# A change to a kernel

A Trainium2 kernel in Tile. Each change is traced through the code before it is run; then its result is given, and at the end why.

## The inputs

From the reference program:

~~~python
D_MODEL = 1024
BATCH = 1
SEQ = 256
DEPTH = 1
D_MIX = D_MODEL
D_SSM = D_MIX // 2
D_ATTN = D_MIX - D_SSM
SSM_GROUP = 16
N_SSM_GROUPS = D_SSM // SSM_GROUP
SSM_STATE = 64
DT_MIN = 1e-3
DT_MAX = 1e-1
HEAD_DIM = 64
N_HEADS = D_ATTN // HEAD_DIM
MOBA_BLOCK = 256
MOBA_TOPK = 3
Q_CHUNK = 16
D_FF = -(-8 * D_MODEL // (3 * 256)) * 256
RMS_EPS = 1e-6
kernel_name = "hybrid_s5_moba_block"
_first_inputs = setup_inputs
_narrow_inputs = setup_inputs
~~~

The reference program's inputs, by name, type and shape:

~~~text
x: float32 [1, 256, 1024]
g_pre_mix: float32 [1, 1024]
w_in: float32 [1, 1024, 2048]
ssm_a_re: float32 [1, 32, 64]
ssm_a_im: float32 [1, 32, 64]
ssm_log_dt: float32 [1, 32]
ssm_b_re: float32 [1, 32, 64, 16]
ssm_b_im: float32 [1, 32, 64, 16]
ssm_c_re: float32 [1, 32, 16, 64]
ssm_c_im: float32 [1, 32, 16, 64]
ssm_d: float32 [1, 32, 16]
w_glu: float32 [1, 512, 512]
b_glu: float32 [1, 512]
g_ssm_out: float32 [1, 512]
g_attn_out: float32 [1, 512]
w_out: float32 [1, 1024, 1024]
g_post_mix: float32 [1, 1024]
g_pre_ffn: float32 [1, 1024]
w_gate: float32 [1, 1024, 2816]
w_up: float32 [1, 1024, 2816]
w_down: float32 [1, 2816, 1024]
g_post_ffn: float32 [1, 1024]
~~~

## The kernel

This version passes the check below. Parts that the changes do not touch are left out, as marked.

~~~python
import math
from contextlib import ExitStack
import concourse.bass as bass
import concourse.tile as tile
from concourse import mybir
from concourse.masks import make_identity
from concourse._compat import with_exitstack
F32 = mybir.dt.float32
F32R = mybir.dt.float32r
I32 = mybir.dt.int32
AF = mybir.ActivationFunctionType
ALU = mybir.AluOpType
P = 128
D = 1024
DH = 512
S = 256
NT = 2
NK = D // P
# ... lines 19 to 21 left out
GP = 16
HG = GP // 2
T4 = 4
NC = S // T4
EPS = 1e-6
RND = 12582912.0
NEG = -1.0e30
N_LATE = 6
N_HELD = 2
# ... lines 31 to 42 stand in the diff
def _split_const(v, bits):
    parts = []
    for b in bits:
        q = 2.0 ** (b - math.floor(math.log2(abs(v))) - 1)
        parts.append(math.floor(v * q) / q)
# ... lines 48 to 59 left out
):
    nc = tc.nc
    const = ctx.enter_context(tc.tile_pool(name="const", bufs=1))
    act = ctx.enter_context(tc.tile_pool(name="act", bufs=1))
    work = ctx.enter_context(tc.tile_pool(name="work", bufs=2))
    small = ctx.enter_context(tc.tile_pool(name="small", bufs=2))
    psum = ctx.enter_context(tc.tile_pool(name="psum", bufs=8, space=bass.MemoryType.PSUM))
    ring = ctx.enter_context(tc.tile_pool(name="ring", bufs=1))
    mixer = ExitStack()
    attn = ctx.enter_context(tc.tile_pool(name="attn", bufs=1))
    ssm = mixer.enter_context(tc.tile_pool(name="ssm", bufs=1))
    engines = {"a": nc.scalar, "v": nc.vector, "p": nc.gpsimd}
    def on(key, usual):
        return engines[ENG.get(key, usual)]
    def cp(key, out, in_, usual="a"):
        e = engines.get(key) or on(key, usual)
        e.copy(out=out, in_=in_) if e is nc.scalar else e.tensor_copy(out=out, in_=in_)
    def scaled(key, out, in_, s, usual="a"):
        if on(key, usual) is nc.scalar:
            nc.scalar.activation(out=out, in_=in_, func=AF.Copy, scale=s)
        else:
            ts(out, in_, s, ALU.mult)
    def bank(name):
        return psum.tile([P, 512], F32, name=name, tag="b")
    def junk():
        return junk_pool[0].tile([P, DH], F32, name="junk", tag="k2" if junk_pool[0] is work else "junk",
                                 bufs=4 if junk_pool[0] is work else 1)
# ... lines 87 to 89 left out
    def k4(name, shape, dt=F32):
        return attn.tile(list(shape), dt, name=name, tag="k4", bufs=9)
    def tt(out, a, b, op, eng=None):
        return (eng or nc.vector).tensor_tensor(out=out, in0=a, in1=b, op=op)
    def stt(out, a, s, b, op0, op1):
        return nc.vector.scalar_tensor_tensor(out=out, in0=a, scalar=s, in1=b, op0=op0, op1=op1)
    def ts(out, a, s1, op0, s2=None, op1=ALU.bypass, eng=None):
        return (eng or nc.vector).tensor_scalar(out=out, in0=a, scalar1=s1, scalar2=s2, op0=op0, op1=op1)
    tiled = lambda w: w[0].rearrange("(kt p) n -> p kt n", p=P)
    w_in_v, w_glu_v, w_out_v, w_gate_v, w_up_v, w_down_v = map(tiled, (w_in, w_glu, w_out, w_gate, w_up, w_down))
    pieces = []
    for sec in (0, 1, 2, 3):
        for hk in range(2):
            pieces.append((w_in_v[:, 4 * hk:4 * hk + 4, 512 * sec:512 * (sec + 1)], 4))
    GLU = len(pieces)
    pieces.append((w_glu_v, 4))
    for kt in (4, 6, 0, 2):
        pieces.append((w_out_v[:, kt:kt + 2, :], 2))
    FFN = len(pieces)
    for g in range(NG):
        gs = slice(256 * g, 256 * (g + 1))
        pieces.append((w_gate_v[:, :, gs], 8))
        pieces.append((w_up_v[:, :, gs], 8))
        if g:
            pieces += [(w_down_v[:, 2 * d:2 * d + 2, :], 2) for d in ((0, 1) if g == 1 else (g,))]
    def split_out(key, hi, lo, src, eng=None):
        cp(key, hi, src)
# ... lines 117 to 123 stand in the diff
                if i > GLU + 2 and self.late is None:
                    return
                src, nk = pieces[i]
                ks = slice(h * nk // 2, (h + 1) * nk // 2)
                pool, n_raw = (ring, 3) if i < GLU + 3 or (2 * i + h) % 6 < 3 else (self.late, 3)
                raw = pool.tile([P, 1024], F32, name="raw", tag="raw", bufs=n_raw)
                for c, k in self.cuts(len(self.raw), nk // 2):
                    nc.sync.dma_start(out=raw[:, c].rearrange("p (k n) -> p k n", k=len(k)), in_=src[:, ks][:, k[0]:k[-1] + 1])
                self.raw.append(raw)
        def cuts(self, n, nk):
            m = nk if n < N_FINE else 1
            return [(slice(1024 * j // m, 1024 * (j + 1) // m), range(nk * j // m, nk * (j + 1) // m)) for j in range(m)]
        def conv(self, n):
            while self.converted < min(n, 2 * len(pieces)):
                i, h = divmod(self.converted, 2)
# ... lines 139 to 157 stand in the diff
        (ah, al), (bh, bl) = lhs, rhs
        nc.tensor.matmul(out=acc, lhsT=ah, rhs=bh, start=start, stop=False)
        nc.tensor.matmul(out=acc, lhsT=ah, rhs=bl, start=False, stop=False)
        nc.tensor.matmul(out=acc, lhsT=al, rhs=bh, start=False, stop=stop)
    x_v = x[0].rearrange("(t c j) d -> t j c d", t=NT, j=T4)
    out_v = out[0].rearrange("(t c j) d -> t j c d", t=NT, j=T4)
    x_sb = [act.tile([P, D], F32, name=f"x{t}") for t in range(NT)]
# ... lines 165 to 169 left out
    b_nat = ssm.tile([32, 2048], F32, name="b_nat", tag="k8", bufs=3)
    c_nat = ssm.tile([32, 2048], F32, name="c_nat", tag="k8", bufs=3)
# ... lines 172 to 200 left out
    def rsqrt_mean(parts, n, tag, scale=1.0):
        s, v, y, q = (small.tile([P, m], F32, name=nm, tag=tag + nm) for nm, m in (("ss", 2), ("rv", 1), ("ry", 1), ("rq", 1)))
        for i, a in enumerate(parts):
            if on(f"sq{tag}{i}", "a") is nc.scalar:
                nc.scalar.activation(out=junk(), in_=a, func=AF.Square, accum_out=s[:, i:i + 1])
# ... lines 206 to 221 stand in the diff
        ts(d, ident, r, ALU.mult, scale, ALU.mult)
        return d
    def transposed(key, src, t, dst, nkt, gain=None, diag=None):
        cols = slice(P * t, P * (t + 1))
        for k0 in range(0, nkt, 4):
            tp = bank("tp")
            for i in range(4):
                o, a = tp[:, P * i:P * (i + 1)], src[:, P * (k0 + i):P * (k0 + i + 1)]
                if diag is None:
# ... lines 231 to 245 stand in the diff
            tasks[name] = fn(*args)
            return fn
        return add
# ... lines 249 to 268 stand in the diff
        for i in range(N_WARM):
            nc.tensor.matmul(out=wp[:, 0:P], lhsT=ones, rhs=ones, start=True, stop=True)
            yield
    @task("x")
    def load_x():
        for t in range(NT):
            for j in range(T4):
                (nc.scalar if t else nc.sync).dma_start(out=x_sb[t][32 * j:32 * j + 32, :], in_=x_v[t, j])
            yield
    @task("lg")
# ... lines 279 to 281 left out
    @task("lp")
# ... lines 283 to 303 left out
    par = const.tile([P, 80], F32, name="par")
    a_ri = par[:, 0:32].rearrange("p (r g) -> p r g", r=2)
    a_re, a_im, l_dt, d_sk = (par[:, GP * i:GP * (i + 1)] for i in range(4))
    gain_pre, gain_ssm, gain_att = par[:, 64:72], par[:, 72:76], par[:, 76:80]
    id32 = ident[0:32, 0:32]
    @task("z")
    def blanks():
        for i, b in enumerate(blank):
            on(f"z{i}", "p").memset(b, 0.0)
            yield
    @task("par")
    def parameters():
        after("lp")
# ... lines 317 to 321 left out
        nc.vector.tensor_copy(out=par[:, 0:64], in_=gt[:, 0:64])
        yield
    @task("g2")
    def mixer_gains():
        nc.sync.dma_start(out=b_glu_sb, in_=b_glu.broadcast_to([P, DH]))
        nc.sync.dma_start(out=gains2[0:4, :], in_=rows(g_ssm_out))
        nc.sync.dma_start(out=gains2[4:8, :], in_=rows(g_attn_out))
        gt = bank("gt")
        nc.tensor.transpose(out=gt[:, 0:32], in_=gains2, identity=id32)
# ... lines 331 to 357 stand in the diff
    def project_u():
        u_ps.extend(bank("u_ps") for _ in range(NT))
        for hk in range(2):
            w = W.get(hk)
# ... lines 362 to 368 stand in the diff
    @task("r")
# ... lines 370 to 377 stand in the diff
            yield
    def sm(name, n=1, dt=F32, tag=None):
        return ssm.tile([P, GP] if n == 1 else [P, n, GP], dt, name=name, tag=tag or name)
    def exp_exact(out, src):
        a, m, k, r = (sm("exp_" + n) for n in "amkr")
# ... lines 383 to 396 stand in the diff
        tt(q1, a, wide(b[:, 0]), ALU.mult)
        tt(q2, a, wide(b[:, 1]), ALU.mult)
        tt(z[:, :, 0], q1[:, :, 0], q2[:, :, 1], ALU.subtract)
        tt(z[:, :, 1], q1[:, :, 1], q2[:, :, 0], ALU.add)
    dt, mag, ang, ard, rnd, red, ared = (sm(n) for n in ("dt", "mag", "ang", "ard", "rnd", "red", "ared"))
    trig = sm("trig", 2)
    mag4, fr, fh = sm("mag4"), sm("fr"), sm("fh")
    lam = ssm.tile([P, T4, 2, GP], F32, name="lam")
    cf = ssm.tile([P, T4, 2, GP], F32, name="cf")
    lam_in = sm("lam_in", T4)
    a_g, lam_g = sm("a_g", 2), sm("lam_g", 4)
    def regrouped(key, dst, src):
        for g in range(2):
            for a in range(2):
                cp(f"{key}{g}{a}", dst[64 * a:64 * (a + 1), :, g:GP:2], src[64 * g:64 * (g + 1), :, a:GP:2], "v")
    @task("ag")
    def regrouped_a():
        after("par")
        regrouped("ag", a_g, a_ri)
        yield
# ... lines 417 to 461 stand in the diff
    @task("fr")
    def frequencies():
        after("la")
        tt(mag4, mag, mag, ALU.mult)
        ts(fr, red, 0.5 / math.pi, ALU.mult)
        tt(mag4, mag4, mag4, ALU.mult)
        ts(fh, fr, 3072.0, ALU.add, 3072.0, ALU.subtract)
        tt(fr, fr, fh, ALU.subtract)
# ... lines 470 to 472 left out
    @task("bt")
    def transposed_b():
        after("lb")
# ... lines 476 to 481 left out
    @task("ct")
    def transposed_c():
        after("lc z")
# ... lines 485 to 498 stand in the diff
        after("u r")
# ... lines 500 to 505 stand in the diff
    @task("rr")
    def factors_row():
        after("r")
# ... lines 509 to 536 stand in the diff
        t1 = k2("bt", (P, HG // 2, T4, 2, 16))
        shp = [P, T4, HG, 16]
        order = lambda x: x.rearrange("p q j g h -> p j q g h")
        w_r, w_i = (cf[:, :, n, gs].unsqueeze(3).broadcast_to(shp) for n in range(2))
# ... lines 541 to 547 stand in the diff
            tp = bank("tp")
# ... lines 549 to 558 stand in the diff
        kp = bank("kp")
        for i in range(HG // 2):
            g0 = HG * hf + 2 * i
# ... lines 562 to 564 left out
                                 start=(i == 0 and n == 0), stop=(i == HG // 2 - 1 and n == 1))
            yield
        kv = kp[:, 0:32 * HG].rearrange("p (q g a h) -> p g q a h", a=2, g=2, h=16)
# ... lines 568 to 574 stand in the diff
        after("par")
        last = slice(P - 32, P)
        diag_d.append(k2("diag_d", (P, GP, 32))[last])
        tt(diag_d[0], ident[last, last].unsqueeze(1).broadcast_to([32, GP, 32]),
           d_sk[last].unsqueeze(2).broadcast_to([32, GP, 32]), ALU.mult, on("dd", "p"))
        yield
    @task("tf")
    def toeplitz_rest():
        after("dd to0 to1")
        last = slice(P - 32, P)
        tt(toep[last, :, T4 - 1], toep[last, :, T4 - 1], diag_d.pop(), ALU.add, on("tf", "p"))
# ... lines 586 to 588 left out
    qk = ssm.tile([P, 2, 4, S], F32, name="qk", tag="k8", bufs=3)
    def project_t(sec):
        after("xt")
        acc = [bank("qk_ps") for _ in range(2)]
        for hk in range(2):
            w = W.get(2 + 2 * sec + hk)
# ... lines 595 to 611 left out
    def project_v():
        after("xt r")
        v_ps = [bank("v_ps") for _ in range(NT)]
        for hk in range(2):
            w = W.get(6 + hk)
            for t in range(NT):
                for i in range(4):
                    k = 4 * hk + i
                    mm3(v_ps[t], x_pair(k, t), w[i], k == 0, k == NK - 1)
                    yield
        v_sb.append(k4("v_sb", (P, NT, NH, HD)))
        for t in range(NT):
            scaled(f"v{t}", v_sb[0][:, t], v_ps[t].rearrange("p (h d) -> p h d", h=NH), r_tok[t])
# ... lines 625 to 628 left out
    @task("ph")
    def phases():
        after("fr")
        sph = k4("sph", (P, 3, GP, 2, 8))
        sa, sb, sc = (sph[:, i] for i in range(3))
# ... lines 634 to 657 stand in the diff
    def ssm_states(hf):
        after(f"ut bm{hf} ph")
        if not st:
            st.update({n: k4(n, (P, GP, NC)) for n in ("yr", "yi", "t1", "t2")})
        gs = slice(HG * hf, HG * (hf + 1))
        yr, yi, t1, t2 = (st[n][:, gs] for n in ("yr", "yi", "t1", "t2"))
        flat = lambda t: t.rearrange("p g c -> p (g c)")
        sp = [bank("s_ps") for _ in range(2)]
        for i in range(HG):
            for s, bm in zip(sp, (bm_r, bm_i)):
                nc.tensor.matmul(out=s[:, NC * i:NC * (i + 1)], lhsT=bm[:, HG * hf + i],
                                 rhs=u_t[:, :, HG * hf + i, :], start=(i == 0), stop=(i == HG - 1))
            if i % 2:
# ... lines 671 to 693 stand in the diff
        after(f"ss{hf} om tf")
        if not z_act:
            z_act.append(k4("z_act", (P, NT, GP, 32)))
        gs = slice(HG * hf, HG * (hf + 1))
        yp = bank("yp")
        for i in range(HG):
            gp = HG * hf + i
            o = yp[:, NC * i:NC * (i + 1)]
            nc.tensor.matmul(out=o, lhsT=toep[:, gp].rearrange("p i h -> p (i h)"), rhs=u_t[:, :, gp, :],
                             start=(i == 0), stop=False)
            for n, (cm, xx) in enumerate(((cm_r, st["t1"]), (cm_i, st["t2"]))):
                nc.tensor.matmul(out=o[:, 1:], lhsT=cm[:, gp].rearrange("p k g h -> p (k g h)"),
# ... lines 706 to 711 stand in the diff
    mask = const.tile([P, 2 * P], F32, name="mask")
    @task("mk")
    def causal_mask():
# ... lines 715 to 721 left out
    mx = [small.tile([P, NH], F32, name="mx") for _ in range(NT)]
    sums = [small.tile([P, NH], F32, name="sums") for _ in range(NT)]
    sc_sb = {}
    def scores(n, t, h0, nh):
        after("q k mk r")
        nk = P * (t + 1)
        sc = sc_sb[n] = k4("sc", (P, nh, nk))
        sp = [bank("sp") for _ in range(2)]
        for i in range(nh):
            h = h0 + i
            rw = slice(HD * (h % 2), HD * (h % 2 + 1))
            nc.tensor.matmul(out=sp[h % 2][:, nk * (i // 2):nk * (i // 2 + 1)],
                             lhsT=qk[rw, 0, h // 2, P * t:P * (t + 1)], rhs=qk[rw, 1, h // 2, 0:nk],
                             start=(i < 2), stop=(i >= nh - 2))
        yield
        for i in range(nh):
            h = h0 + i
# ... lines 739 to 744 stand in the diff
    def exponents(n, t, h0, nh):
        after(f"sc{n}")
        sc = sc_sb[n]
        for i in range(nh):
# ... lines 749 to 764 stand in the diff
        sc = sc_sb.pop(n)
        if h0 == 0:
            av[t] = bank("av")
        pt = k4("pt", (P, nh, t + 1, P))
        for n in range(2):
            tp = bank("tp")
# ... lines 771 to 776 stand in the diff
            h = h0 + i
            for kt in range(t + 1):
# ... lines 779 to 781 left out
    def attended(t):
        after("wt1 wt2 g2" if t else "wt0 g2")
        nc.vector.reciprocal(out=sums[t], in_=sums[t])
# ... lines 785 to 792 stand in the diff
        y_sb[t] = k2("y")
        nc.vector.transpose(out=y_sb[t], in_=z_act[0][:, t].rearrange("p g c -> p (g c)"))
# ... lines 795 to 802 stand in the diff
        if not w_glu_parts:
            w_glu_parts.extend(W.get(GLU))
# ... lines 805 to 837 stand in the diff
        for g in (g_post_mix, g_pre_ffn, g_post_ffn):
            row = k4("g_row", (P, D))
            nc.sync.dma_start(out=row, in_=g.broadcast_to([P, D]))
            g_rows.append(row)
        yield
    pools = {}
    @task("close")
    def mixer_done():
        after("so0 so1 sc0 sc1 sc2")
        mixer.close()
# ... lines 848 to 873 stand in the diff
            hx.extend([k4("hx", (P, 4, S), F32R) for _ in range(2)] for _ in range(2))
        xg = k4("xg", (P, D))
        halves = [slice(DH * n, DH * (n + 1)) for n in range(2)]
        diag = None
# ... lines 878 to 892 stand in the diff
                mm3(gu[:, S * n:S * (n + 1)], tuple(p[:, P * b:P * (b + 1)] for p in w[k]),
                    tuple(a[:, k % 4] for a in hx[k // 4]), n == 0 and k == 0, n == 1 and k == NK - 1)
    def gate_up_by_token(gu, t, pair):
        for n, w in enumerate(pair):
# ... lines 897 to 902 stand in the diff
        tt(f, f, gu[:, S:], ALU.mult)
        return f
    def parts(f, place=None, eng=None):
        fh, fl = place or (pools["ffn"].tile([P, S], F32R, name=m, tag=m, bufs=4) for m in ("fh", "fl"))
        split_out("fh", fh, fl, f, eng)
        return fh, fl
    def down(f, w, t, first, last, halves=(0, 1)):
        cols = slice(P * t, P * (t + 1))
        for n in halves:
            mm3(acc[t][n], tuple(a[:, cols] for a in f), tuple(p[:, DH * n:DH * (n + 1)] for p in w), first, last)
    first_w, ft = {}, {}
    def first_groups(t, g):
        after(f"hx{t}")
# ... lines 916 to 924 stand in the diff
            nc.tensor.transpose(out=ft[g][:, S * b + P * t:S * b + P * (t + 1)],
                                in_=f[:, P * b:P * (b + 1)], identity=ident)
        yield
    for hf in range(2):
        task(f"bm{hf}", hf)(input_matrices)
        task(f"to{hf}", hf)(toeplitz)
        task(f"ss{hf}", hf)(ssm_states)
        task(f"so{hf}", hf)(ssm_out)
        task("qk"[hf], hf)(project_t)
# ... lines 934 to 937 left out
    for t in range(NT):
        task(f"at{t}", t)(attended)
        task(f"yt{t}", t)(mixer_output)
# ... lines 941 to 947 stand in the diff
    run(ORDER)
    assert finished == set(tasks), set(tasks) - finished
    dbg("mix_hi", mix[0].bitcast(F32)); dbg("mix_lo", mix[1].bitcast(F32))
    dbg("x1", x_sb[0])
    acc = [[bank("f_ps") for _ in range(2)] for _ in range(NT)]
    late = []
    for g in range(2):
        w = W.get(FFN + 4 + g)
        late += [(parts(ft[g][:, S * b:S * (b + 1)]), w[b], g == 0 and b == 0) for b in range(2)]
    for g in range(2, NG):
        W.conv(2 * (FFN + 3 * g + 6))
        wg, wu, wd = (W.get(FFN + 3 * g + i) for i in range(3))
        held = k4("held", (P, 2, 2, S), F32R) if g >= NG - N_HELD else None
        for b in range(2):
            gu = bank("gu")
            gate_up(gu, b, (wg, wu))
            while late and g < NG - N_HELD:
                f, w, first = late.pop(0)
                for t in range(NT):
                    down(f, w, t, first, False)
            place = (held[:, b, 0], held[:, b, 1]) if held is not None else None
            late.append((parts(gated_linear(gu), place, on("fl", "v")), wd[b], False))
    for t in range(NT):
        for n in range(2):
# ... lines 972 to 978 stand in the diff
def kernel(**inputs):
    import numpy as _np
    import concourse.bacc as _bacc
    import concourse.tile as _tile
    from concourse import mybir as _mybir
    from concourse.bass_utils import run_bass_kernel_spmd as _run
    nc = _bacc.Bacc("TRN2", target_bir_lowering=False, num_devices=1)
    arrays, args = {}, []
    for name in _INS:
        a = _np.ascontiguousarray(inputs[name])
        arrays[f"in_{name}_dram"] = a
        args.append(nc.dram_tensor(f"in_{name}_dram", a.shape, _mybir.dt.from_np(a.dtype), kind="ExternalInput").ap())
    args.append(nc.dram_tensor("out_0_dram", (1, S, D), F32, kind="ExternalOutput").ap())
# ... lines 992 to 995 left out
~~~

## The check

Each version is built for the chip and then run in the instruction-level simulator with its race detector on. The run must end, and the outputs must be finite and agree with the reference within bounds. A version can fail by a data race, a semaphore race, a deadlock, NaN or inf, wrong values, a read of memory that it has not written, or a refusal by the build. The simulator fills memory that was never written with NaN and refuses most reads of bytes that still belong to an earlier tile. Tile gives a tile its slot at its first write; tiles of one tag take their slots in the order in which the code first writes them, while other ready work may be reordered; a deadlock over slots is found when the kernel is built. The race detector takes semaphore waits and drains, with what follows from them, as order. Queue order serves between TensorE's matmuls and transposes, except in the row-tile case below; on another engine it does not order a compute instruction's write after an earlier compute instruction's read, whatever the distance. It also counts as data races, when nothing orders them, two engines on one PSUM bank and 32-partition quadrant, reads included; two matmuls from different row tiles of one tiling mode into one bank and quadrant; and two Pool instructions in which different Q7 cores both read or both write the same 16 partitions, the cores being counted from each operand's start partition. A wait on an engine's compute instruction covers its earlier compute instructions. Most reads of SBUF or PSUM bytes last written under another tensor's name are refused, padding included.

## Change 1, to the kernel above

~~~diff
--- before.py
+++ after.py
@@ -31,12 +31,12 @@
 N_WARM = 11
 N_FINE = 3
 ORDER = """
-wm x:1 lp lg x lw z:2 par la:1 la xt:2 z xt cv:10 r u:2 cv:9 lc mk lb u:5 bt ct:1 cv:3 rr q:19 ag cf u q:1 fr k:1 ph
-k:16 ct bm0 k om dd q:3 to0 q:2 ut bm1 ss0 q v:4 to1 tf ss1 sc1 sc0 v so0:1 g2 sc2 ex0 wt0:2 so0 so1 ex2 wt0 ex1
-wt1:2 yt0 wt1 wt2:2 at0 gr gl0 yt1 wt2 po00 nm0 close po10 at1 cv gl1 po01:1 nm1 po01 po11:2 re0 hx0 po11 cv:13 re1
-ff01:1 ff00:1 hx1 ff01 ff00 ff11 ff10
+wm x:1 lp lg x lw z:2 par xt:1 xt:2 z xt u:16 la r xs lc mk lb u cv:3 lo:3 ag bt ct fr ph rr cv:1 lo:1 q:16 cf2 cv:2 lo:2 q bm0:6 ut
+cv:2 lo:2 k:16 bm0 cf3 om dd cv:2 lo:2 k to0 bm1 ss0 cv:2 lo:2 v:16 cv:1 lo:1 v to1 tf ss1 sc1 sc0 cv lo so0 g2 sc2 ex0 wt0 so1 ex2 wt0 ex1
+wt1 yt0 wt2 cv:1 lo:1 at0 gr gl0 yt1 cv:1 lo:1 gl1 po000 nm0 close cv lo at1 po001 po100 po101 po010 po011 nm1 po110 po111 re0 hx0 cv:3 lo:3 cv:2 lo:2 re1
+ff01 ff00 hx1 ff11 ff10
 """
-ON_POOL = set()
+PLAIN = (0, 1)
 ON_DVE = {(10, 0), (10, 1), (15, 0)}
 ENG = {"fm11": "p", "ma00": "v", "ma01": "v", "ma10": "v", "ma11": "v", "ms01": "v", "na0": "v", "na1": "v",
        "ns0": "v", "sqr00": "v", "sqrx1": "v", "xt1": "v", "z1": "v", "z2": "v"}
@@ -117,7 +117,7 @@
         tt(lo, src, hi.bitcast(F32), ALU.subtract, eng)
     class Weights:
         def __init__(self):
-            self.ready, self.raw, self.converted, self.late = {}, [], 0, None
+            self.ready, self.raw, self.converted, self.late, self.lows = {}, [], 0, None, []
         def load(self, n):
             while len(self.raw) < min(n, 2 * len(pieces)):
                 i, h = divmod(len(self.raw), 2)
@@ -139,19 +139,28 @@
                 self.load(self.converted + 1)
                 if self.converted >= len(self.raw):
                     return
-                nk = pieces[i][1] // 2
-                m = 2 * (i - GLU - 1) + h
-                pool, n_w = (ring, 5) if m < 4 or m % 11 in (0, 1, 2, 3, 10) else (self.late, N_LATE)
-                hi, lo = (pool.tile([P, 1024], F32R, name=m, tag=m, bufs=n_w) for m in ("w_hi", "w_lo"))
-                eng = nc.gpsimd if (i, h) in ON_POOL else nc.vector
-                for c, _ in self.cuts(self.converted, nk):
-                    split_out("v" if (i, h) in ON_DVE else "a", hi[:, c], lo[:, c], self.raw[self.converted][:, c], eng)
-                hi, lo = (w.rearrange("p (k n) -> p k n", k=nk) for w in (hi, lo))
-                self.ready.setdefault(i, []).extend((hi[:, k], lo[:, k]) for k in range(nk))
+                nk, raw = pieces[i][1] // 2, self.raw[self.converted]
+                if i in PLAIN:
+                    self.ready.setdefault(i, []).extend(raw.rearrange("p (k n) -> p k n", k=nk)[:, k] for k in range(nk))
+                else:
+                    m = 2 * (i - GLU - 1) + h
+                    pool, n_w = (ring, 5) if m < 4 or m % 11 in (0, 1, 2, 3, 10) else (self.late, N_LATE)
+                    hi, lo = (pool.tile([P, 1024], F32R, name=m, tag=m, bufs=n_w) for m in ("w_hi", "w_lo"))
+                    for c, _ in self.cuts(self.converted, nk):
+                        cp("v" if (i, h) in ON_DVE else "a", hi[:, c], raw[:, c])
+                        self.lows.append((i, lo[:, c], raw[:, c], hi[:, c]))
+                    hi, lo = (w.rearrange("p (k n) -> p k n", k=nk) for w in (hi, lo))
+                    self.ready.setdefault(i, []).extend((hi[:, k], lo[:, k]) for k in range(nk))
                 self.raw[self.converted] = None
                 self.converted += 1
+        def low(self, n):
+            for _ in range(min(n, len(self.lows))):
+                _, lo, raw, hi = self.lows.pop(0)
+                tt(lo, raw, hi.bitcast(F32), ALU.subtract)
         def get(self, i, ahead=0):
             self.conv(2 * (i + 1 + ahead))
+            while self.lows and self.lows[0][0] <= i:
+                self.low(1)
             return self.ready.pop(i)
     W = Weights()
     def mm3(acc, lhs, rhs, start, stop):
@@ -206,16 +215,24 @@
             else:
                 nc.vector.tensor_tensor_reduce(out=junk(), in0=a, in1=a, scale=1.0, scalar=0.0, op0=ALU.mult,
                                                op1=ALU.add, accum_out=s[:, i:i + 1])
+            yield
         if len(parts) == 2:
             stt(v, s[:, 0:1], n * EPS, s[:, 1:2], ALU.add, ALU.add)
         else:
             ts(v, s[:, 0:1], n * EPS, ALU.add)
+        yield
         ts(y.bitcast(I32), v.bitcast(I32), -0.5, ALU.mult, float(0x5F3759DF), ALU.add)
+        yield
         stt(q, y, v, y, ALU.mult, ALU.mult)
+        yield
         stt(q, q, -10.0 / 3.0, q, ALU.add, ALU.mult)
+        yield
         stt(y, q, 5.0, y, ALU.add, ALU.mult)
+        yield
         stt(q, y, v, y, ALU.mult, ALU.mult)
+        yield
         stt(y, q, -64.0 / 3.0, y, ALU.add, ALU.mult)
+        yield
         return y, scale * math.sqrt(n) * -27.0 / 1024.0
     def diagonal(r, scale):
         d = small.tile([P, P], F32, name="dg", tag="dg")
@@ -231,15 +248,22 @@
                     nc.tensor.transpose(out=o, in_=a, identity=ident)
                 else:
                     nc.tensor.matmul(out=o, lhsT=a, rhs=diag, start=(i == 0), stop=(i == 3))
+            yield
             if gain is None:
-                split_out(key, dst[0][:, k0:k0 + 4, cols], dst[1][:, k0:k0 + 4, cols], tp.rearrange("p (k t) -> p k t", k=4))
+                hi, lo, v = dst[0][:, k0:k0 + 4, cols], dst[1][:, k0:k0 + 4, cols], tp.rearrange("p (k t) -> p k t", k=4)
+                cp(key, hi, v)
+                yield
+                tt(lo, v, hi.bitcast(F32), ALU.subtract)
+                yield
                 continue
             for i in range(4):
                 g = gain[:, k0 + i:k0 + i + 1]
                 hi, lo = (d[:, k0 + i, cols] for d in dst)
                 v = tp[:, P * i:P * (i + 1)]
                 scaled(f"{key}{i}", hi, v, g)
+                yield
                 stt(lo, v, g, hi.bitcast(F32), ALU.mult, ALU.subtract)
+                yield
     tasks, finished = {}, set()
     def task(name, *args):
         def add(fn):
@@ -249,20 +273,39 @@
     def after(names):
         missing = [n for n in names.split() if n not in finished]
         assert not missing, missing
+    traced, last = [0], {}
+    pinned = (nc.tensor.engine, nc.vector.engine, nc.scalar.engine)
+    def pin(each=True):
+        ins = nc.cur_bb.bb.instructions
+        for i in ins[traced[0]:]:
+            if i.engine in pinned:
+                if i.engine in last:
+                    tc.add_manual_dep(i, last[i.engine], mybir.DependencyInfo(
+                        mybir.DependencyClass.NoSync, mybir.DependencyReason.DATA), reason="order")
+                if each:
+                    last[i.engine] = i.name
+        traced[0] = len(ins)
     def run(order):
         for entry in order.split():
             name, _, n = entry.partition(":")
             if name == "cv":
                 W.conv(W.converted + int(n or 1))
+                pin()
+                continue
+            if name == "lo":
+                W.low(int(n or 1))
+                pin()
                 continue
             if name == "lw":
                 W.load(len(W.raw) + int(n or 1))
+                pin()
                 continue
             for _ in range(int(n or 1000)):
                 if name in finished:
                     break
                 if next(tasks[name], tasks) is tasks:
                     finished.add(name)
+                pin()
     @task("wm")
     def warm_up():
         wp = bank("wp")
@@ -331,27 +374,36 @@
         nc.vector.tensor_copy(out=par[:, 72:80], in_=gt[:, 0:8])
         yield
     xt = [act.tile([P, NK, S], F32R, name=m, tag=m) for m in ("xt_hi", "xt_lo")]
-    have = set()
+    have, xf = set(), []
     @task("xt")
     def transposed_x():
         after("lg x")
         gt = bank("gt")
         nc.tensor.transpose(out=gt[:, 0:32], in_=gains, identity=id32)
         nc.vector.tensor_copy(out=gain_pre, in_=gt[:, 0:8])
+        yield
         tps = [bank("tp") for _ in range(NK // 2)]
+        xf.extend(k4("xf", (P, 4, S)) for _ in range(2))
         for t in range(NT):
             for k in range(NK):
                 nc.tensor.transpose(out=tps[k // 2][:, S * (k % 2) + P * t:S * (k % 2) + P * (t + 1)],
                                     in_=x_sb[t][:, P * k:P * (k + 1)], identity=ident)
             yield
         for k in range(NK):
-            g, v = gain_pre[:, k:k + 1], tps[k // 2][:, S * (k % 2):S * (k % 2 + 1)]
-            scaled(f"xt{k}", xt[0][:, k], v, g)
-            stt(xt[1][:, k], v, g, xt[0][:, k].bitcast(F32), ALU.mult, ALU.subtract)
+            scaled(f"xt{k}", xf[k // 4][:, k % 4], tps[k // 2][:, S * (k % 2):S * (k % 2 + 1)], gain_pre[:, k:k + 1])
             have.add(k)
             yield
+    @task("xs")
+    def split_x():
+        after("xt")
+        for h in range(2):
+            ks = slice(4 * h, 4 * h + 4)
+            cp(f"xs{h}", xt[0][:, ks], xf[h])
+            yield
+            tt(xt[1][:, ks], xf[h], xt[0][:, ks].bitcast(F32), ALU.subtract)
+            yield
     def x_pair(k, t):
-        assert k in have
+        assert "xs" in finished
         return tuple(a[:, k, P * t:P * (t + 1)] for a in xt)
     u_ps = []
     @task("u")
@@ -362,7 +414,9 @@
             for i in range(4):
                 for t in range(NT):
                     k = 4 * hk + i
-                    mm3(u_ps[t], x_pair(k, t), w[i], k == 0, k == NK - 1)
+                    assert k in have
+                    nc.tensor.matmul(out=u_ps[t], lhsT=xf[k // 4][:, k % 4, P * t:P * (t + 1)], rhs=w[i],
+                                     start=k == 0, stop=k == NK - 1)
                     yield
     r_tok, q_scale = [], []
     SC = HD ** -0.5
@@ -370,8 +424,9 @@
     def token_factors():
         after("x")
         for t in range(NT):
-            r, c = rsqrt_mean([x_sb[t][:, DH * n:DH * (n + 1)] for n in range(2)], D, "r0")
+            r, c = yield from rsqrt_mean([x_sb[t][:, DH * n:DH * (n + 1)] for n in range(2)], D, "r0")
             ts(r, r, c, ALU.mult)
+            yield
             r_tok.append(r)
             q_scale.append(small.tile([P, 1], F32, name="q_scale"))
             ts(q_scale[t], r, SC, ALU.mult)
@@ -383,14 +438,20 @@
         e = sm("exp_e", dt=I32)
         ts(a, src, -87.0, ALU.max, 88.0, ALU.min)
         ts(m, a, 1.0 / math.log(2.0), ALU.mult, RND + 127.0, ALU.add)
+        yield
         ts(k, m, RND + 127.0, ALU.subtract)
         ts(e, m.bitcast(I32), 23, ALU.logical_shift_left)
+        yield
         stt(r, k, -LN2[0], a, ALU.mult, ALU.add)
         stt(r, k, -LN2[1], r, ALU.mult, ALU.add)
         ts(a, r, 1.0 / 5040.0, ALU.mult)
+        yield
         for c in (720.0, 120.0, 24.0, 6.0, 2.0, 1.0):
             stt(a, a, 1.0 / c, r, ALU.add, ALU.mult)
+            if c in (120.0, 6.0):
+                yield
         stt(out, a, 1.0, e.bitcast(F32), ALU.add, ALU.mult)
+        yield
     def cmul(z, a, b, n):
         q1, q2 = (ssm.tile([P, n, 2, GP], F32, name=m, tag=m) for m in ("q1", "q2"))
         wide = lambda c: c.unsqueeze(1).unsqueeze(1).broadcast_to([P, n, 2, GP])
@@ -417,45 +478,57 @@
     @task("la")
     def eigenvalues():
         after("par")
-        exp_exact(dt, l_dt)
+        yield from exp_exact(dt, l_dt)
         tt(ang, a_im, dt, ALU.mult)
         ts(rnd, ang, 0.5 / math.pi, ALU.mult, RND, ALU.add)
         ts(rnd, rnd, RND, ALU.subtract)
+        yield
         stt(red, rnd, -TWO_PI[0], ang, ALU.mult, ALU.add)
         stt(red, rnd, -TWO_PI[1], red, ALU.mult, ALU.add)
         stt(red, rnd, -TWO_PI[2], red, ALU.mult, ALU.add)
+        yield
         ts(red, red, -3.1415925, ALU.max, 3.1415925, ALU.min)
         stt(ared, red, -1.0, red, ALU.mult, ALU.max)
+        yield
         nc.scalar.activation(out=trig[:, 1], in_=red, func=AF.Sin)
         nc.scalar.activation(out=trig[:, 0], in_=ared, func=AF.Sin, scale=-1.0, bias=half_pi)
         yield
         tt(ard, a_re, dt, ALU.mult)
-        exp_exact(mag, ard)
+        yield from exp_exact(mag, ard)
         tt(lam[:, 0], trig, mag.unsqueeze(1).broadcast_to([P, 2, GP]), ALU.mult)
         yield
-    @task("cf")
+    @task("cf2")
     def coefficients():
         after("la")
         after("ag")
         cmul(lam[:, 1:2], lam[:, 0:1], lam[:, 0], 1)
+        yield
         regrouped("lg", lam_g, lam[:, 0:2].rearrange("p k r g -> p (k r) g"))
+        yield
         l_re, l_im, a_re, a_im = lam_g[:, 0], lam_g[:, 1], a_g[:, 0], a_g[:, 1]
         sq, nr, den = sm("sq", 2), sm("nr"), sm("den")
         z1, z2 = sm("z1", 2), sm("z2", 2)
         tt(sq, a_g, a_g, ALU.mult)
         tt(den, sq[:, 0], sq[:, 1], ALU.add)
         nc.vector.reciprocal(out=den, in_=den)
+        yield
         ts(nr, l_re, -1.0, ALU.add)
         tt(z1[:, 1], l_im, a_re, ALU.mult)
         tt(z2[:, 0], l_im, a_im, ALU.mult)
         tt(z1[:, 0], nr, a_re, ALU.mult)
         tt(z2[:, 1], nr, a_im, ALU.mult)
+        yield
         tt(z1[:, 0], z1[:, 0], z2[:, 0], ALU.add)
         tt(z1[:, 1], z1[:, 1], z2[:, 1], ALU.subtract)
         tt(cf[:, 3], z1, den.unsqueeze(1).broadcast_to([P, 2, GP]), ALU.mult)
+        yield
         cmul(cf[:, 2:3], cf[:, 3:4], lam_g[:, 0:2], 1)
+        yield
         cmul(cf[:, 0:2], cf[:, 2:4], lam_g[:, 2:4], 2)
         yield
+    @task("cf3")
+    def powers():
+        after("cf2")
         cmul(lam[:, 2:4], lam[:, 0:2], lam[:, 1], 2)
         ts(lam_in, lam[:, :, 1], -1.0, ALU.mult)
         yield
@@ -485,14 +558,16 @@
         ps = bank("c_ps")
         for h in range(16):
             nc.tensor.transpose(out=ps[:, 32 * h:32 * h + 32], in_=c_nat[:, P * h:P * (h + 1)], identity=id32)
+        yield
         cp("c_sb", c_sb, ps.rearrange("p (h r g) -> p r g h", h=16, r=2))
         yield
         for g in range(2):
             for a in range(2):
                 rows, src = slice(64 * a, 64 * (a + 1)), c_sb[64 * g:64 * (g + 1), :, a:GP:2]
                 cp(f"c{g}{a}", c_0[rows, 0, g:GP:2, a], src[:, 0])
+                yield
                 scaled(f"d{g}{a}", c_0[rows, 1, g:GP:2, a], src[:, 1], -1.0)
-        yield
+                yield
     u_t = ssm.tile([P, NT, GP, 32], F32, name="u_t")
     @task("ut")
     def transposed_u():
@@ -500,6 +575,7 @@
         for t in range(NT):
             u_n = k2("u_n")
             scaled(f"un{t}", u_n, u_ps[t], r_tok[t])
+            yield
             nc.vector.transpose(out=u_t[:, t].rearrange("p g c -> p (g c)"), in_=u_n)
             yield
     r_row = ssm.tile([P, S], F32, name="r_row")
@@ -509,28 +585,32 @@
         rp = bank("rp")
         for t in range(NT):
             nc.tensor.transpose(out=rp[:, P * t:P * (t + 1)], in_=r_tok[t].broadcast_to([P, P]), identity=ident)
+            yield
         cp("rr", r_row, rp[:, 0:S])
         yield
     @task("om")
     def output_matrices():
-        after("cf ct")
+        after("cf2 cf3 ct")
         shp = [P, T4, GP, 16]
         t1, t2 = k4("ct", shp), k4("ct", shp)
         l_r, l_i = (w.unsqueeze(3).broadcast_to(shp) for w in (lam[:, :, 0], lam_in))
         c_r, c_i = (c_sb[:, n].unsqueeze(1).broadcast_to(shp) for n in range(2))
         for m, (w1, w2, cm, op) in enumerate(((l_r, l_i, cm_r, ALU.add), (l_i, l_r, cm_i, ALU.subtract))):
             tt(t1, c_r, w1, ALU.mult)
+            yield
             tt(t2, c_i, w2, ALU.mult)
+            yield
             tt(t1, t1, t2, op)
+            yield
             for g in range(2):
                 hs = slice(64 * g, 64 * (g + 1))
                 cp(f"om{m}{g}", cm[hs, :, :, g, :].rearrange("p g j h -> p j g h"), t1[hs])
-            yield
+                yield
     bm_r = ssm.tile([P, GP, P], F32, name="bm_r", tag="k8", bufs=3)
     bm_i = ssm.tile([P, GP, P], F32, name="bm_i", tag="k8", bufs=3)
     in_b = {}
     def input_matrices(hf):
-        assert "cf" in finished or next(tasks["cf"], 1) is None
+        assert "cf2" in finished
         after("bt")
         gs = slice(HG * hf, HG * (hf + 1))
         b = in_b[hf] = k4("in_b", (P, 2, HG // 2, T4, 2, 16))
@@ -541,7 +621,9 @@
         m_r, m_i = (nat_t["b"][:, n, gs].unsqueeze(1).broadcast_to(shp) for n in range(2))
         for n, (w1, w2, op) in enumerate(((w_r, w_i, ALU.subtract), (w_i, w_r, ALU.add))):
             tt(order(b[:, n]), m_r, w1, ALU.mult)
+            yield
             tt(order(t1), m_i, w2, ALU.mult)
+            yield
             tt(b[:, n], b[:, n], t1, op, on(f"bs{hf}{n}", "v"))
             yield
         for n, dst in enumerate((bm_r, bm_i)):
@@ -549,10 +631,11 @@
             for i in range(HG // 2):
                 nc.tensor.transpose(out=tp[:, P * i:P * (i + 1)], in_=b[:, n, i].rearrange("p j g h -> p (j g h)"),
                                     identity=ident)
+            yield
             for g in range(2):
                 scaled(f"bm{hf}{n}{g}", dst[:, gs, 64 * g:64 * (g + 1)], tp.rearrange("p (b q) -> p b q", q=64),
                        own[:, g:g + 1])
-            yield
+                yield
     def toeplitz(hf):
         after(f"ct bm{hf}")
         b = in_b.pop(hf)
@@ -568,7 +651,7 @@
         to = toep[:, HG * hf:HG * (hf + 1), T4 - 1].rearrange("p (q a) (g h) -> p g q a h", g=2, a=2)
         for g in range(2):
             scaled(f"to{hf}{g}", to[:, g], kv[:, g], own[:, g:g + 1])
-        yield
+            yield
     diag_d = []
     @task("dd")
     def skip_diagonal():
@@ -634,24 +717,33 @@
         nb = n_f.unsqueeze(1).broadcast_to([P, GP, 2, 8])
         wide = lambda a: a.unsqueeze(2).unsqueeze(3).broadcast_to([P, GP, 2, 8])
         tt(sa, nb, wide(fh), ALU.mult)
+        yield
         tt(sb, nb, wide(fr), ALU.mult)
+        yield
         tt(sc, sa, sb, ALU.add)
+        yield
         ts(sc, sc, RND, ALU.add, RND, ALU.subtract)
+        yield
         tt(sa, sa, sc, ALU.subtract)
+        yield
         tt(sa, sa, sb, ALU.add)
         yield
         shp = [P, GP, 8, 8]
         pha, phb = (k4(n, (P, GP, NC)) for n in ("pha", "phb"))
         tt(pha.rearrange("p g (a b) -> p g a b", a=8), sa[:, :, 0].unsqueeze(3).broadcast_to(shp),
            sa[:, :, 1].unsqueeze(2).broadcast_to(shp), ALU.add, on("pha", "v"))
+        yield
         ts(phb, pha, RND, ALU.add, RND, ALU.subtract)
+        yield
         tt(pha, pha, phb, ALU.subtract, on("phs", "v"))
         yield
         cp("decay", decay, mag4.unsqueeze(2).broadcast_to([P, GP, NC]))
         nc.gpsimd.memset(decay[:, :, 0:1], 0.0)
         yield
         nc.scalar.activation(out=rot_s, in_=pha, func=AF.Sin, scale=2.0 * math.pi * (1.0 - 1e-7))
+        yield
         nc.scalar.activation(out=phb, in_=pha, func=AF.Abs)
+        yield
         nc.scalar.activation(out=rot_c, in_=phb, func=AF.Sin, scale=-2.0 * math.pi, bias=half_pi)
         yield
     st = {}
@@ -671,23 +763,28 @@
                 yield
         s_r, s_i = (s.rearrange("p (g c) -> p g c", c=NC) for s in sp)
         rc, rs = rot_c[:, gs], rot_s[:, gs]
-        tt(yr, s_r, rc, ALU.mult)
-        tt(t1, s_i, rs, ALU.mult)
-        tt(yi, s_i, rc, ALU.mult)
-        tt(t2, s_r, rs, ALU.mult)
-        yield
-        tt(yr, yr, t1, ALU.add, on(f"s{hf}6", "v"))
-        tt(yi, yi, t2, ALU.subtract, on(f"s{hf}7", "v"))
+        for o, p, q in ((yr, s_r, rc), (t1, s_i, rs), (yi, s_i, rc), (t2, s_r, rs)):
+            tt(o, p, q, ALU.mult)
+            yield
+        tt(yr, yr, t1, ALU.add)
+        yield
+        tt(yi, yi, t2, ALU.subtract)
+        yield
         for y in (yr, yi):
             nc.vector.tensor_tensor_scan(out=flat(y), data0=flat(decay[:, gs]), data1=flat(y), initial=0.0,
                                          op0=ALU.mult, op1=ALU.add)
-        yield
-        tt(t1, yr, rc, ALU.mult, on(f"s{hf}0", "v"))
-        tt(t2, yi, rs, ALU.mult, on(f"s{hf}1", "v"))
-        tt(yi, yi, rc, ALU.mult, on(f"s{hf}2", "v"))
-        tt(t1, t1, t2, ALU.subtract, on(f"s{hf}3", "v"))
-        tt(t2, yr, rs, ALU.mult, on(f"s{hf}4", "v"))
-        tt(t2, t2, yi, ALU.add, on(f"s{hf}5", "v"))
+            yield
+        tt(t1, yr, rc, ALU.mult)
+        yield
+        tt(t2, yi, rs, ALU.mult)
+        yield
+        tt(yi, yi, rc, ALU.mult)
+        yield
+        tt(t1, t1, t2, ALU.subtract)
+        yield
+        tt(t2, yr, rs, ALU.mult)
+        yield
+        tt(t2, t2, yi, ALU.add)
         yield
     z_act = []
     def ssm_out(hf):
@@ -706,6 +803,7 @@
                                  rhs=xx[:, gp, 0:NC - 1], start=False, stop=(i == HG - 1 and n == 1))
             if i % 2:
                 yield
+        yield
         nc.scalar.activation(out=z_act[0][:, :, gs, :].rearrange("p t g c -> p g t c"),
                              in_=yp.rearrange("p (g t c) -> p g t c", g=HG, t=NT), func=AF.Gelu_apprx_tanh)
         yield
@@ -739,6 +837,7 @@
             nc.vector.tensor_tensor_reduce(out=sc[:, i], in0=sp[h % 2][:, nk * (i // 2):nk * (i // 2 + 1)],
                                            in1=mask[:, 2 * P - nk:], scale=1.0, scalar=-3.0e38,
                                            op0=ALU.add, op1=ALU.max, accum_out=mx[t][:, h:h + 1])
+            yield
         hs = slice(h0, h0 + nh)
         ts(mx[t][:, hs], mx[t][:, hs], r_tok[t], ALU.mult, -SC, ALU.mult)
         yield
@@ -749,16 +848,18 @@
             h = h0 + i
             nc.scalar.activation(out=sc[:, i], in_=sc[:, i], func=AF.Exp, scale=q_scale[t],
                                  bias=mx[t][:, h:h + 1], accum_out=sums[t][:, h:h + 1])
-        yield
+            yield
     mix = []
     def into_mix(y, t, k0, gain, n, scale, tag):
         after("u q k v")
         if not mix:
             mix.extend(act.tile([P, NK, S], F32R, name=m, tag=m) for m in ("xt_hi", "xt_lo"))
-        r, c = rsqrt_mean([y], n, "r" + tag, scale)
+        r, c = yield from rsqrt_mean([y], n, "r" + tag, scale)
         ts(r, r, c, ALU.mult)
+        yield
         scaled(f"n{tag}{t}", y, y, r)
-        transposed("m" + tag + str(t), y, t, [m[:, k0:k0 + 4] for m in mix], 4, gain)
+        yield
+        yield from transposed("m" + tag + str(t), y, t, [m[:, k0:k0 + 4] for m in mix], 4, gain)
     av = {}
     def weighted(n, t, h0, nh):
         after(f"ex{n} v")
@@ -771,6 +872,7 @@
             for i in range(4):
                 hh, kt = nh // 2 * n + i // (t + 1), i % (t + 1)
                 nc.tensor.transpose(out=tp[:, P * i:P * (i + 1)], in_=sc[:, hh, P * kt:P * (kt + 1)], identity=ident)
+            yield
             cp(f"pt{t}{n}", pt[:, nh // 2 * n:nh // 2 * (n + 1)].rearrange("p h k q -> p (h k q)"), tp)
             yield
         for i in range(nh):
@@ -785,8 +887,8 @@
         at = k2("at", (P, NH, HD))
         tt(at, av.pop(t).rearrange("p (h d) -> p h d", h=NH), sums[t].unsqueeze(2).broadcast_to([P, NH, HD]), ALU.mult)
         dbg(f"at{t}", at)
-        into_mix(at.rearrange("p h d -> p (h d)"), t, 4, gain_att, DH, 1.0, "a")
-        yield
+        yield
+        yield from into_mix(at.rearrange("p h d -> p (h d)"), t, 4, gain_att, DH, 1.0, "a")
     y_sb, yt, gated = {}, [], {}
     def mixer_output(t):
         after("so0 so1")
@@ -795,8 +897,8 @@
         dbg(f"y{t}", y_sb[t])
         if not yt:
             yt.extend(k4(m, (P, 4, S), F32R) for m in ("yt_hi", "yt_lo"))
-        transposed(f"yt{t}", y_sb[t], t, yt, 4)
-        yield
+        yield
+        yield from transposed(f"yt{t}", y_sb[t], t, yt, 4)
     w_glu_parts = []
     def gate(t):
         after(f"yt{t} g2")
@@ -805,33 +907,35 @@
         zp = bank("zp")
         for k in range(4):
             mm3(zp, tuple(a[:, k, P * t:P * (t + 1)] for a in yt), w_glu_parts[k], k == 0, k == 3)
+            yield
         zs = k2("zs")
         tt(zs, zp, b_glu_sb, ALU.add)
+        yield
         nc.scalar.activation(out=zs, in_=zs, func=AF.Tanh, scale=0.5)
+        yield
         stt(zs, zs, 1.0, y_sb[t], ALU.add, ALU.mult)
         gated[t] = zs
         yield
     def gated_norm(t):
         after(f"gl{t}")
-        into_mix(gated.pop(t), t, 0, gain_ssm, 4.0 * DH, 0.5, "s")
-        yield
+        yield from into_mix(gated.pop(t), t, 0, gain_ssm, 4.0 * DH, 0.5, "s")
     acc = [[None, None] for _ in range(NT)]
     w_o = {}
-    def project_out(half, t):
+    def project_out(half, t, pc):
         after(f"nm{t}" if half else f"at{t}")
-        if half not in w_o:
-            w_o[half] = W.get(GLU + 1 + 2 * half) + W.get(GLU + 2 + 2 * half)
-        w = w_o[half]
+        if (half, pc) not in w_o:
+            w_o[half, pc] = W.get(GLU + 1 + 2 * half + pc)
+        w = w_o[half, pc]
         cols = slice(P * t, P * (t + 1))
         for n in range(2):
             first = acc[t][n] is None
             if first:
                 acc[t][n] = bank("o_ps")
-            for i in range(4):
-                k = 4 * (1 - half) + i
+            for i in range(2):
+                k = 4 * (1 - half) + 2 * pc + i
                 mm3(acc[t][n], tuple(m[:, k, cols] for m in mix), tuple(p[:, DH * n:DH * (n + 1)] for p in w[i]),
-                    first and i == 0, half == 1 and i == 3)
-            yield
+                    first and i == 0, half == 1 and pc == 1 and i == 1)
+                yield
     g_rows = []
     @task("gr")
     def gain_rows():
@@ -848,26 +952,27 @@
         pools["ffn"] = junk_pool[0] = W.late = ctx.enter_context(tc.tile_pool(name="ffn", bufs=1))
         yield
     def residual(t, gain, tag, store=False):
-        r, c = rsqrt_mean(acc[t], D, "r" + tag)
+        r, c = yield from rsqrt_mean(acc[t], D, "r" + tag)
         ms = []
         for n in range(2):
             ms.append(k2("m"))
             if on(f"{tag}m{t}{n}", "v") is nc.vector:
                 stt(ms[n], acc[t][n], c, gain[:, DH * n:DH * (n + 1)], ALU.mult, ALU.mult)
+                yield
             else:
                 nc.scalar.mul(out=ms[n], in_=acc[t][n], mul=c)
                 tt(ms[n], ms[n], gain[:, DH * n:DH * (n + 1)], ALU.mult, nc.gpsimd)
         for n in range(2):
             ns = slice(DH * n, DH * (n + 1))
             stt(x_sb[t][:, ns], ms[n], r, x_sb[t][:, ns], ALU.mult, ALU.add)
+            yield
             if store:
                 for j in range(T4):
                     (nc.scalar if j % 2 else nc.sync).dma_start(out=out_v[t, j][:, ns], in_=x_sb[t][32 * j:32 * j + 32, ns])
     hx = []
     def mixed(t):
-        after(f"po0{t} po1{t} gr close")
-        residual(t, g_rows[0], "m")
-        yield
+        after(f"po0{t}0 po0{t}1 po1{t}0 po1{t}1 gr close")
+        yield from residual(t, g_rows[0], "m")
     def ffn_input(t):
         after(f"re{t}")
         if not hx:
@@ -878,15 +983,19 @@
         if t == 0:
             for n, ns in enumerate(halves):
                 tt(xg[:, ns], x_sb[t][:, ns], g_rows[1][:, ns], ALU.mult, on(f"xg{t}{n}", "v"))
-            diag = diagonal(*rsqrt_mean([x_sb[t][:, ns] for ns in halves], D, "rx"))
+                yield
+            r, c = yield from rsqrt_mean([x_sb[t][:, ns] for ns in halves], D, "rx")
+            diag = diagonal(r, c)
+            yield
         else:
-            r, c = rsqrt_mean([x_sb[t][:, ns] for ns in halves], D, "rx")
+            r, c = yield from rsqrt_mean([x_sb[t][:, ns] for ns in halves], D, "rx")
             ts(r, r, c, ALU.mult)
+            yield
             for ns in halves:
                 stt(xg[:, ns], x_sb[t][:, ns], r, g_rows[1][:, ns], ALU.mult, ALU.mult)
+                yield
         for n in range(2):
-            transposed(f"hx{t}{n}", xg[:, DH * n:DH * (n + 1)], t, hx[n], 4, None, diag)
-        yield
+            yield from transposed(f"hx{t}{n}", xg[:, DH * n:DH * (n + 1)], t, hx[n], 4, None, diag)
     def gate_up(gu, b, pair):
         for n, w in enumerate(pair):
             for k in range(NK):
@@ -897,6 +1006,7 @@
             for k in range(NK):
                 mm3(gu[:, S * n:S * (n + 1)], tuple(a[:, k % 4, P * t:P * (t + 1)] for a in hx[k // 4]), w[k],
                     n == 0 and k == 0, n == 1 and k == NK - 1)
+                yield
     def gated_linear(gu):
         f = pools["ffn"].tile([P, S], F32, name="f", bufs=2)
         nc.scalar.activation(out=f, in_=gu[:, 0:S], func=AF.Silu)
@@ -916,9 +1026,12 @@
         if g not in first_w:
             first_w[g] = W.get(FFN + 2 * g), W.get(FFN + 2 * g + 1)
         gu = bank("gu")
-        gate_up_by_token(gu, t, first_w[g])
-        yield
-        f = gated_linear(gu)
+        yield from gate_up_by_token(gu, t, first_w[g])
+        f = pools["ffn"].tile([P, S], F32, name="f", bufs=2)
+        nc.scalar.activation(out=f, in_=gu[:, 0:S], func=AF.Silu)
+        yield
+        tt(f, f, gu[:, S:], ALU.mult)
+        yield
         if g not in ft:
             ft[g] = bank("ft")
         for b in range(2):
@@ -941,7 +1054,8 @@
         task(f"gl{t}", t)(gate)
         task(f"nm{t}", t)(gated_norm)
         for i in range(2):
-            task(f"po{i}{t}", i, t)(project_out)
+            for pc in range(2):
+                task(f"po{i}{t}{pc}", i, t, pc)(project_out)
             task(f"ff{t}{i}", t, i)(first_groups)
         task(f"re{t}", t)(mixed)
         task(f"hx{t}", t)(ffn_input)
@@ -972,7 +1086,9 @@
             for i, (f, w, first) in enumerate(late):
                 down(f, w, t, first, i == len(late) - 1, (n,))
     for t in range(NT):
-        residual(t, g_rows[2], "f", True)
+        for _ in residual(t, g_rows[2], "f", True):
+            pass
+    pin(False)
 _INS = ['x', 'g_pre_mix', 'w_in', 'ssm_a_re', 'ssm_a_im', 'ssm_log_dt', 'ssm_b_re', 'ssm_b_im',
         'ssm_c_re', 'ssm_c_im', 'ssm_d', 'w_glu', 'b_glu', 'g_ssm_out', 'g_attn_out', 'w_out',
         'g_post_mix', 'g_pre_ffn', 'w_gate', 'w_up', 'w_down', 'g_post_ffn']
~~~

### Trace

**1. The hunks, in order.**
- ORDER is rewritten: `lo` entries, `xs`, `cf2`/`cf3`, and three-digit `po` names appear. `ON_POOL` goes and `PLAIN = (0, 1)` arrives.
- `Weights`: pieces 0 and 1 are served as raw F32. For the others, hi is traced in `conv` and lo in `low`. Tags `raw`, `w_hi`, `w_lo`.
- `rsqrt_mean`, `transposed`, `exp_exact`, `into_mix`, `residual` and `gate_up_by_token` become generators.
- `pin` adds NoSync edges on TensorE, VectorE and ScalarE.
- `xt`: two `xf` tiles of tag `k4`, [128,4,256]. `xs` splits them into `xt_hi`/`xt_lo`. `u` is a single F32 matmul per k and t.
- `cf` is split in two. Added yields appear in many tasks. `po` is cut by piece. The first FFN groups are inlined, and the tail runs `pin(False)`.

**2. Generators.** Is a call now left undriven? `rsqrt_mean` is reached through `yield from` in `r`, `into_mix`, `residual` and `ffn_input`. `transposed` is driven in `into_mix`, `mixer_output` and `ffn_input`, and `exp_exact` twice in `la`. The final residual is driven by `for _ in residual(...): pass`. `diagonal(r, c)` now gets the unpacked return. The printed call sites are all covered.

**3. Order and `after`.** Does any task run before its predecessors?
- `u:16` runs all 2×4×2 matmuls and the later `u` ends the generator. `ut` follows.
- `q` needs `xs`; `r xs` stands ahead of it.
- `cf2` follows `la` and `ag`. `bm0:6` follows `cf2` and `bt`. `om` follows `cf2 cf3 ct`. `bm` reads only `cf`, which `cf2` writes completely; `lam[:,2:4]` and `lam_in` come from `cf3`, before `om`.
- `po` names are half, t, pc. `po100` needs `nm0`, which stands earlier; `po010` needs `at1`; `po110` needs `nm1`. `re0` comes after `po000 po001 po100 po101`.

The printed tasks all occur in ORDER, so the final assertion has nothing visible to trip on.

**4. Plain weights.** `raw` has 3 ring slots, and halves 0 to 3 are now read by TensorE itself. Half 3 takes half 0's slot. Its readers are the k = 0 and 1 matmuls, traced before `W.get(1)` issues the load. The four pieces `raw...[:, k]` are [128,512] F32, and `xf` gives a [128,128] F32 stationary operand. The dtypes match, and 512 columns is within the one-bank output limit that the Trainium skill's TensorE page sets. Start is k = 0 and stop k = 7. `assert k in have` holds because `xt` finished. `xf` is written on ScalarE (VectorE for k = 1) before either reader, so each byte has a writer.

**5. Raw slots when lo is late.** Halves 4, 5 and 6 are converted by `cv:3` and hold 3 raw slots until `lo:3`. Exactly three fit, and the lows are traced next. Later pairs are `cv:1 lo:1` (or `cv lo`), `cv:2 lo:2` and, after `hx0`, one `cv:3 lo:3`. After `hx0`, raw half 26 goes to ring (26%6=2), 27 and 28 to late; then 29 goes late and 30 to ring. Could a matmul read an unwritten lo? `get` runs `while self.lows and self.lows[0][0] <= i: self.low(1)` before it returns, so no.

**6. Converted ring, 5 slots.** Counts after each `cv`: 7, 8, 10, 12, 14, 16, 17, 18, 19, 20, 21.
- Pieces 2 and 3 hold 4 slots. `q:16` comes before piece 4 is converted. Part of `project_t` is left out, but even if `q:16` does not exhaust piece 2, those matmuls do not wait on ScalarE's copy of piece 4.
- Pieces 4+5, 5+6 and 6+7 then hold 4 each. Pieces 8 and 9 hold 4. Piece 8 is finished by `gl1`, and 9 and 10 hold 4.
- Pieces 11 and 12 have m = 4..7: late, 4 of 6, with `close` already run.
- Pieces 13 to 16: ring gets 14h0, 14h1, 15h0, 15h1, 16h0 = 5; late gets 13h0, 13h1, 16h1 = 3.

Nothing overflows in the pinned part.

**7. The tail.** `W.conv(50)` at g = 2 traces twelve halves before their lows, more than the raw slots. Is that a cycle? These instructions are pinned only to the last run instruction by `pin(False)`, not to each other. A raw tile was already held until its subtraction and each w tile until its matmuls. Those edges are unchanged; only the trace position of lo moved. Lows are FIFO, so the first-write order of `w_lo` still follows piece order.

**8. `k4`, 9 slots.** `xf` takes 2 and is dead after `u:16` and `xs`, before `ph` takes 3. Next is `in_b` with two `ct`. At `ss0`: `in_b1`, `v_sb` soon, and four `st` = 6. At `wt0`: `t1`, `t2`, `v_sb`, `z_act`, `sc0`, `sc1`, `sc2` = 7, since `yr` and `yi` died in `ss1`; `pt` makes 8. With `gr`: `z_act`, two `yt` and three rows make 6. At `hx1`: four `hx`, three rows, two `xg` = 9 at most. It fits.

**9. `k8` and `k2`.** `k8` has three slots. The first writes are now c_nat, b_nat, qk, bm_r, bm_i, because `q` ends before the transposes of `bm0`. The last two need the slots of b_nat and c_nat, whose readers `bt` and `ct` are traced earlier. `k2` has four slots: `y0`, `at`, `junk`; later `zs0`, `zs1`, `junk`. The most is 3 among the printed uses.

**10. PSUM banks, 8.** `xt`: gt and four tp, then two `u_ps`. `q` adds 2, `bt` one that is held until `bm1` reads it, and `rr`/`ct` one transient each while `u_ps` lives, so at most 5. The v, sc and wt stages hold few. From `po000`, four `acc` plus `av1` and a tp = 6. The tail has four `f_ps`, two `ft` and gu = 7. Same-bank reads by ScalarE and VectorE in `xt` (k = 0 and 1) touch one tile, and Tile orders such pairs.

**11. The pin edges.** Could they close a cycle? `tc.add_manual_dep(i, last[i.engine], ...)` puts the later instruction behind the earlier one, in the from/to-name form that the call takes. Each edge runs backwards in trace order, as data edges do, and steps 5 to 10 show slots freed earlier in trace during the pinned part. NoSync edges remove no data wait, so no race follows.

**12. Values and mix reuse.** `project_out` uses k = 4·(1−half)+2·pc+i with pieces 9 to 12 at kt 4, 6, 0, 2: these agree. Start is set only on each bank's first matmul, and stop at half 1, pc 1, i 1. `mix` reuses `xt_hi`/`xt_lo` only after `u q k v`. F32 for `u` loses no precision against the hi/lo sum.

**13. Weighing.** No fault survives. The riskiest new access is TensorE reading `raw` directly while later loads want its slot. It closes with the u matmuls being traced before the reloading `W.get(1)` and the later `cv:3`. What remains is the unseen `project_t` lines and the builder's treatment of the pins. The forecast is that it passes.

Verdict before the run: it passes the check (chance of passing: 83 in 100).

### Result

The version passed the check.

## Why change 1 passed

A near version deadlocked:

~~~text
DeadlockException: Deadlock detected!
Tile raw_1555 (needed by I-1556, InstDMACopy from kernel.py::131) is waiting for a slot of tag 'raw' (without tag= or offset=, a tile's tag is its name) of pool 'ffn' (bufs=3); all of that tag's slots are held by raw_1312, raw_1317, raw_1550.
Tile w_hi_1250 (needed by I-1252, InstTensorCopy from kernel.py::76) is waiting for a slot of tag 'w_hi' (without tag= or offset=, a tile's tag is its name) of pool 'ring' (bufs=5); all of that tag's slots are held by w_hi_1167, w_hi_1238, w_hi_1243, w_hi_910, w_hi_998.
[cut]
~~~

From that version to this one:

~~~diff
--- before.py
+++ after.py
@@ -34,5 +34,5 @@
 wm x:1 lp lg x lw z:2 par xt:1 xt:2 z xt u:16 la r xs lc mk lb u cv:3 lo:3 ag bt ct fr ph rr cv:1 lo:1 q:16 cf2 cv:2 lo:2 q bm0:6 ut
 cv:2 lo:2 k:16 bm0 cf3 om dd cv:2 lo:2 k to0 bm1 ss0 cv:2 lo:2 v:16 cv:1 lo:1 v to1 tf ss1 sc1 sc0 cv lo so0 g2 sc2 ex0 wt0 so1 ex2 wt0 ex1
-wt1 yt0 wt2 cv:1 lo:1 at0 gr gl0 yt1 cv:2 lo:2 po00 nm0 close po10 at1 gl1 po01 nm1 po11 re0 hx0 cv:3 lo:3 cv:3 lo:3 re1
+wt1 yt0 wt2 cv:1 lo:1 at0 gr gl0 yt1 cv:1 lo:1 gl1 po000 nm0 close cv lo at1 po001 po100 po101 po010 po011 nm1 po110 po111 re0 hx0 cv:3 lo:3 cv:2 lo:2 re1
 ff01 ff00 hx1 ff11 ff10
 """
@@ -922,9 +922,9 @@
     acc = [[None, None] for _ in range(NT)]
     w_o = {}
-    def project_out(half, t):
+    def project_out(half, t, pc):
         after(f"nm{t}" if half else f"at{t}")
-        if half not in w_o:
-            w_o[half] = W.get(GLU + 1 + 2 * half) + W.get(GLU + 2 + 2 * half)
-        w = w_o[half]
+        if (half, pc) not in w_o:
+            w_o[half, pc] = W.get(GLU + 1 + 2 * half + pc)
+        w = w_o[half, pc]
         cols = slice(P * t, P * (t + 1))
         for n in range(2):
@@ -932,8 +932,8 @@
             if first:
                 acc[t][n] = bank("o_ps")
-            for i in range(4):
-                k = 4 * (1 - half) + i
+            for i in range(2):
+                k = 4 * (1 - half) + 2 * pc + i
                 mm3(acc[t][n], tuple(m[:, k, cols] for m in mix), tuple(p[:, DH * n:DH * (n + 1)] for p in w[i]),
-                    first and i == 0, half == 1 and i == 3)
+                    first and i == 0, half == 1 and pc == 1 and i == 1)
                 yield
     g_rows = []
@@ -972,5 +972,5 @@
     hx = []
     def mixed(t):
-        after(f"po0{t} po1{t} gr close")
+        after(f"po0{t}0 po0{t}1 po1{t}0 po1{t}1 gr close")
         yield from residual(t, g_rows[0], "m")
     def ffn_input(t):
@@ -1055,5 +1055,6 @@
         task(f"nm{t}", t)(gated_norm)
         for i in range(2):
-            task(f"po{i}{t}", i, t)(project_out)
+            for pc in range(2):
+                task(f"po{i}{t}{pc}", i, t, pc)(project_out)
             task(f"ff{t}{i}", t, i)(first_groups)
         task(f"re{t}", t)(mixed)
~~~

The narrow place is the `ring` pool's five `w_hi`/`w_lo` slots. Pieces 8, 9 and 10 (`w_glu` and two of `w_out`) are six halves, all sent there: `m < 4` holds for each. Piece 8 keeps two slots until the matmuls of `gl1`, and `pin` fixes TensorE in trace order.

In the near version `cv:2 lo:2` brings the conversions to 21, so halves 16 to 20 fill five slots. Then `po00`, traced before `gl1`, calls `W.get` for pieces 9 and 10 together and converts half 21, a sixth. Its copy waits for a piece 8 slot; piece 8 waits for `gl1`; `gl1` is pinned behind `po00`, which needs half 21.

The message agrees: `w_hi_1250` waits on tag `w_hi` of `ring` with five holders, and its instruction is an InstTensorCopy, as (10, 1) in `ON_DVE` gives. The pairing of ids with halves is likely, and the `raw_1555` wait is likely downstream.

Here `cv:1 lo:1 gl1 po000` puts `gl1` first with four halves held, and `W.get(GLU + 1 + 2 * half + pc)` fetches one piece at a time. Pieces 9 and 10 then hold four. The rule, slots held until the last reader against a fixed engine order, follows from the code and the message.

On a chip. No chip run of this version is shown, and a pass in the simulator leaves that open.

The trace in hindsight. The forecast was right. Step 6 decided it: its counts 7 to 21 recount (though not for "each `cv`": the last two entries, `cv:3` and `cv:2`, bring 29 and 31 and are left out), and "Piece 8 is finished by gl1, and 9 and 10 hold 4" is the protecting fact.

Step 10 is false in "From `po000`, four `acc` plus `av1` and a tp = 6": `at1` pops `av1` before `po010` makes `acc[1]`, so in trace order the most there is two `acc`, `av1` and a tp, 4, then four `acc` and a tp, 5, at `nm1`.

Step 13 ranks the raw weight reads as riskiest; the near run shows the ring slots were.

Steps 6 and 13 leaned on the left-out `project_t` lines, and step 9 on the unprinted `k2`. The pass settles the doubts about those lines and the pins for the build and simulator.

To carry over. When a change pins engine order in a kernel with slot-limited weight tiles, count the converted halves held at each fetch in the pinned part, and check that the readers that free a slot are traced before any pinned instruction that needs the next one.
